# A change to a kernel

A Trainium2 kernel in raw Bass. Each change is traced through the code before it is run; then its result is given, and at the end why.

## The inputs

From the reference program:

~~~python
D_MODEL = 1024
BATCH = 1
SEQ = 1024
DEPTH = 2
GRID_W = 64
CTX_LEN = 256
N_MOD = 6
EPS = 1e-6
ROPE_BASE = 10000.0
QBLK = 128
NEG_INF = -1e30
A_HEADS = 12
A_NOPE = 64
A_ROPE = 32
A_QK = A_NOPE + A_ROPE
A_V = 64
A_Q_LORA = 256
A_KV_LORA = 128
A_IN = A_Q_LORA + A_KV_LORA + A_ROPE
B_GROUPS = 4
B_GDIM = 64
B_WIDTH = B_GROUPS * B_GDIM
EVEN_IN = A_IN + B_WIDTH
EVEN_MIX = A_HEADS * A_V + B_WIDTH
C_HEADS = 12
C_KV_HEADS = 4
C_GROUP = C_HEADS // C_KV_HEADS
C_HDIM = 64
C_WINDOW = 128
C_QW = C_HEADS * C_HDIM
C_KW = C_KV_HEADS * C_HDIM
D_GROUPS = 4
D_GDIM = 64
D_WIDTH = D_GROUPS * D_GDIM
D_WINDOWS = (2, 4, 8, 16)
ODD_IN = C_QW + 2 * C_KW + D_WIDTH
ODD_MIX = C_QW + D_WIDTH
D_FF = 2816
CONV_W = 3
N_EVEN = (DEPTH + 1) // 2
N_ODD = DEPTH // 2
kernel_name = 'hybrid_mla_fnet_swa_pool_dit'
_drawn_inputs = setup_inputs
def setup_inputs(seed: int = 0) -> dict:
    key = jax.random.key(seed)
    ks = iter(jax.random.split(key, 32))
    D = D_MODEL
    def nrm(shape, scale):
        return jax.random.normal(next(ks), shape, jnp.float32) * scale
    def gain(shape):
        return 1.0 + nrm(shape, 0.02)
    return {
        'x': nrm((BATCH, SEQ, D), 1.0),
        'c': nrm((BATCH, D), 1.0),
        'ctx': nrm((BATCH, CTX_LEN, D), 1.0),
        'c_ctx': nrm((D,), 1.0),
        'mod_w': nrm((DEPTH, D, N_MOD * D), 0.5 * D ** -0.5),
        'mod_b': nrm((DEPTH, N_MOD * D), 0.01),
        'norm1_g': gain((DEPTH, D)),
        'norm2_g': gain((DEPTH, D)),
        'mla_w_in': nrm((N_EVEN, D, EVEN_IN), D ** -0.5),
        'mla_cq_g': gain((N_EVEN, A_Q_LORA)),
        'mla_ckv_g': gain((N_EVEN, A_KV_LORA)),
        'mla_w_uq': nrm((N_EVEN, A_Q_LORA, A_HEADS * A_QK), A_Q_LORA ** -0.5),
        'mla_w_ukv': nrm((N_EVEN, A_KV_LORA, A_HEADS * (A_NOPE + A_V)), A_KV_LORA ** -0.5),
        'mla_q_g': gain((N_EVEN, A_QK)),
        'mla_k_g': gain((N_EVEN, A_QK)),
        'fnet_w': nrm((N_EVEN, B_GROUPS, B_GDIM, B_GDIM), B_GDIM ** -0.5),
        'even_w_out': nrm((N_EVEN, EVEN_MIX, D), EVEN_MIX ** -0.5),
        'win_w_in': nrm((N_ODD, D, ODD_IN), D ** -0.5),
        'win_q_g': gain((N_ODD, C_HDIM)),
        'win_k_g': gain((N_ODD, C_HDIM)),
        'win_sink': nrm((N_ODD, C_KV_HEADS, C_GROUP), 0.5),
        'pool_w': nrm((N_ODD, D_GROUPS, D_GDIM, D_GDIM), D_GDIM ** -0.5),
        'pool_scale': 0.5 + nrm((N_ODD, D_WIDTH), 0.1),
        'odd_w_out': nrm((N_ODD, ODD_MIX, D), ODD_MIX ** -0.5),
        'ffn_up': nrm((DEPTH, D, 2 * D_FF), D ** -0.5),
        'ffn_conv_w': nrm((DEPTH, CONV_W, 2 * D_FF), CONV_W ** -0.5),
        'ffn_conv_b': nrm((DEPTH, 2 * D_FF), 0.01),
        'ffn_down': nrm((DEPTH, D_FF, D), D_FF ** -0.5),
    }
def setup_inputs(seed=0):
    import zlib
    import numpy as np
    out = dict(_drawn_inputs(seed))
    spreads = {}
    factors = {'ctx': 3.727,
     'mod_b': 4.363,
     'norm1_g': 8.0,
     'norm2_g': 6.51,
     'mla_cq_g': 8.0,
     'mla_ckv_g': 8.0,
     'mla_q_g': 8.0,
     'mla_k_g': 8.0,
     'win_q_g': 8.0,
     'win_k_g': 8.0,
     'win_sink': 8.0,
     'pool_scale': 4.642,
     'ffn_conv_b': 8.0}
    for name, (base, spread) in spreads.items():
        noise = np.random.default_rng([zlib.crc32(name.encode()), seed]).standard_normal(out[name].shape)
        drawn = base * np.exp(spread * noise) if base else spread * noise
        out[name] = __import__('jax').numpy.asarray(drawn.astype(out[name].dtype))
    for name, factor in factors.items():
        out[name] = (out[name] * factor).astype(out[name].dtype)
    return out
~~~

## The kernel

This version passes the check below. Parts that the changes do not touch are left out, as marked.

~~~python
from contextlib import ExitStack
import numpy as np
import concourse.bass as bass
from concourse import mybir
F32 = mybir.dt.float32
BF16 = mybir.dt.bfloat16
F32R = mybir.dt.float32r
ALU = mybir.AluOpType
ACT = mybir.ActivationFunctionType
AX_X = mybir.AxisListType.X
ds = bass.ds
P = 128
D = 1024
KT = D // P
SEQ, CTX = 1024, 256
T = SEQ + CTX
GRID_W = 64
# ... lines 18 to 20 left out
BANK = 512
CH = [(0, 512), (512, 1024), (1024, 1280)]
STREAMS = [(0, SEQ, 0), (SEQ, T, 1)]
A_HEADS, A_NOPE, A_ROPE, A_V = 12, 64, 32, 64
A_QK = A_NOPE + A_ROPE
A_SCALE = A_QK ** -0.5
C_HEADS, C_KV, C_HD = 12, 4, 64
C_GROUP = C_HEADS // C_KV
C_SCALE = C_HD ** -0.5
# ... lines 30 to 32 left out
C_IDENT, C_ONES, C_BONES, C_R0, C_R1, C_SEL, C_GE, C_LE, C_COSC, C_SINC = [i * P for i in range(10)]
N_CONST = 10 * P
(W_MODB, W_NG, W_CQG, W_CKVG, W_G0, W_G1, W_SINK, W_PS, W_FN, W_PW) = np.cumsum(
    [0, 192, 4 * KT * 2, 2, 1, 2, 2, 12, 2, 256]).tolist()
N_SMALL = W_PW + 256
def constants():
# ... lines 39 to 45 left out
        c[64 + m, C_R0 + 64 + m + 16] = 1
    for b in (0, 64):
# ... lines 48 to 54 stand in the diff
    for b in (0, 64):
        c[b:b + 64, C_COSC + b:C_COSC + b + 64] = np.cos(ang) / 256
        c[b:b + 64, C_SINC + b:C_SINC + b + 64] = -np.sin(ang) / 256
    t = np.arange(SEQ)
    def rope(dim):
        n = dim // 4
        inv = np.float32(10000.0) ** (-np.arange(n, dtype=np.float32) / np.float32(n))
        row, col = (t // GRID_W).astype(np.float32), (t % GRID_W).astype(np.float32)
# ... lines 63 to 79 left out
    half = np.array([1, 2, 4, 8])
# ... lines 81 to 84 left out
def program(nc, a, out):
    ctx = ExitStack()
    with ctx:
        def sb(name, shape, dt=F32):
            return ctx.enter_context(nc.sbuf_tensor(name, shape, dt))
# ... lines 90 to 97 left out
        X = sb("X", [P, KT, T])
        cst = sb("cst", [P, N_CONST])
        sml = sb("sml", [P, N_SMALL])
        mod = sb("mod", [P, DEPTH * N_MOD * KT, 2])
        gsc = sb("gsc", [P, DEPTH * 2 * KT, 2])
        eps = sb("eps", [P, 1])
        identb = sb("identb", [P, P], BF16)
# ... lines 105 to 111 stand in the diff
            assert off + n <= BIGN, (off, n)
            v = BIG[:, off:off + n]
            if len(shape) == 2:
                v = v.rearrange("p (x y) -> p x y", x=shape[0])
            if len(shape) == 3:
                v = v.rearrange("p (x y z) -> p x y z", x=shape[0], y=shape[1])
            return v
        def ps(bank, n, rows=slice(0, P)):
            return PS[rows, bank * BANK:bank * BANK + n]
        ident = cst[:, C_IDENT:C_IDENT + P]
        ones = cst[:, C_ONES:C_ONES + P]
        bones = cst[:, C_BONES:C_BONES + P]
        def moda(layer, which, tile, s, n=1):
            return mod[:, ds((layer * N_MOD + which) * KT + tile, n), s]
        def workspace(tag):
            stack = ExitStack()
            return (stack, stack.enter_context(nc.sbuf_tensor("U" + tag, [P, KT, T], F32)),
                    stack.enter_context(nc.sbuf_tensor("BIG" + tag, [P, BIGN], F32)))
# ... lines 130 to 249 left out
        def linear(tag, w, rhs, K, tiles, tokens, woff, take, prefetch=None):
# ... lines 251 to 253 left out
                s = {n: sem(tag + n) for n in ("w0", "w1", "mm0", "mm1", "taken0", "taken1")}
# ... lines 255 to 281 left out
            def take(dve, m, y):
                for lo, hi, v in [x for x in STREAMS if x[0] < tokens]:
                    xs = X[:, ds(m, 1), lo:hi].rearrange("p o n -> p (o n)")
                    op = dve.scalar_tensor_tensor(out=xs, in0=y[:, lo:hi], scalar=moda(layer, which, m, v), in1=xs,
                                                  op0=ALU.mult, op1=ALU.add)
                return op
# ... lines 288 to 293 left out
                sq = c2.enter_context(nc.sbuf_tensor(tag + "sq", [P, 2, n], F32))
                lnb = c2.enter_context(nc.sbuf_tensor(tag + "lnb", [P, n], F32))
                tt = c2.enter_context(nc.sbuf_tensor(tag + "tt", [P, 2, n], F32))
                s = {n_: sem(tag + n_) for n_ in ("sq", "acc", "ln", "rinv", "t", "uh", "ul")}
# ... lines 298 to 344 left out
        def ffn(layer, n):
# ... lines 346 to 349 left out
            with ExitStack() as c2:
                def buf(name, shape, dt=F32):
                    return c2.enter_context(nc.sbuf_tensor(tag + name, shape, dt))
# ... lines 353 to 377 left out
                def at_least(eng, name, value):
                    if not (isinstance(value, int) and value <= 0):
                        eng.wait_ge(s[name], value)
# ... lines 381 to 490 left out
                def _(dve):
# ... lines 492 to 496 left out
                    def sides(g, place):
                        t_, kind = PLACES[place]
                        q = 4 * g + place
                        x = (cg, cv)[kind]
                        h = psv(UPB[kind])
                        f = kind * FT + 2 * g + t_
                        dve.wait_ge(s["cen"], q + 1)
                        for lo, hi, _ in streams:
                            op = dve.scalar_tensor_tensor(out=x[:, lo + 1:hi], in0=h[:, lo:hi - 1],
                                                          scalar=cw[:, ds(f, 1), 0], in1=x[:, lo + 1:hi],
                                                          op0=ALU.mult, op1=ALU.add)
                        op.then_inc(s["left"], 1)
                        dve.wait_ge(s["left"], q + 1)
                        for lo, hi, _ in streams:
                            op = dve.scalar_tensor_tensor(out=x[:, lo:hi - 1], in0=h[:, lo + 1:hi],
                                                          scalar=cw[:, ds(f, 1), 2], in1=x[:, lo:hi - 1],
                                                          op0=ALU.mult, op1=ALU.add)
                        op.then_inc(s["conv"], 1)
# ... lines 515 to 526 left out
                    def add(g):
                        at_least(dve, "acc", NO * g)
                        for r, (m, c) in enumerate(outs):
                            lo, hi = chunks[c]
                            dve.wait_ge(s["y"], NO * g + r + 1)
                            dve.scalar_tensor_tensor(out=X[:, m, lo:hi], in0=ps(DNB[r % 2], hi - lo),
                                                     scalar=moda(layer, 5, m, 0 if lo < SEQ else 1), in1=X[:, m, lo:hi],
# ... lines 534 to 542 stand in the diff
                        low(g, 3)
# ... lines 544 to 554 left out
        O_H = KT * T
        O_A = O_H + 6 * T
        MIX = big(O_MIX, KT, T)
        H = big(O_H, 6, T)
        def copy_take(dst, tokens):
            def take(dve, m, y):
                return dve.tensor_copy(dst[:, ds(m, 1), :tokens].rearrange("p o n -> p (o n)"), y)
            return take
        V0 = U[:, :, :].rearrange("p k n -> p (k n)")[:, 0:10 * A_HEADS * 65]\
# ... lines 564 to 698 left out
        def heads0():
            o = O_A
            def take(*shape):
                nonlocal o
                v = big(o, *shape)
                o += int(np.prod(shape))
                return v
            qa = [take(T) for _ in range(2)]
            ka = [take(T) for _ in range(2)]
            vs = [take(10, 65) for _ in range(2)]
            wq = [take(256) for _ in range(2)]
# ... lines 710 to 733 stand in the diff
                        eng.wait_ge(s[name], value)
# ... lines 735 to 743 left out
                def _(sp):
                    sp.dma_start(rope[0:A_QK], a["rope0"]).then_inc(s["tab"], 16)
                    def load(p, b):
                        sp.dma_start(wq[b], a["wqk0"][ds(p, 1)].rearrange("o p n -> (o p) n")).then_inc(s[f"w{b}"], 16)
                    load(0, 0)
                    load(1, 1)
                    with sp.Fori(0, 5) as i:
                        sp.wait_ge(s["raw"], 12 * i + 6)
                        load(2 * i + 2, 0)
                        sp.wait_ge(s["raw"], 12 * i + 12)
# ... lines 754 to 768 stand in the diff
                            pool.wait_ge(s["out"], 6 * p + w + 1)
# ... lines 770 to 777 stand in the diff
                        kt, c = units[u]
                        lo, hi = CH[c]
                        at_least(pe, "P", NU * h + u - 1)
                        if u == 0:
                            pe.wait_ge(s["mr"], h + 1)
                        pe.matmul(ps(u % 2, hi - lo), ka[b][0:97, kt * P:(kt + 1) * P], qa[b][0:97, lo:hi],
                                  start=True, stop=True).then_inc(s["S"], 1)
                    def pv(h, b, u):
                        kt, c = units[u]
                        lo, hi = CH[c]
# ... lines 788 to 798 stand in the diff
                        mm.then_inc(s["bc"], 1)
                    def project(p, b, use, w):
                        lo, hi = CH[w % 3]
# ... lines 802 to 808 stand in the diff
                        else:
# ... lines 810 to 812 left out
                        mm.then_inc(s["raw"], 1)
                    def squares(p, w):
# ... lines 815 to 824 stand in the diff
                                project(p, b, use, n)
                            if n:
                                squares(p, n - 1)
# ... lines 828 to 844 stand in the diff
                                mm = pe.matmul(ps(RB + n // 4, BANK, slice(96, 97))[:, (n % 4) * P:(n % 4 + 1) * P],
# ... lines 846 to 855 stand in the diff
                                step(*step_of(u), h + 1, 1 - b, use)
# ... lines 857 to 887 stand in the diff
                        act.wait_ge(s["nt"], 6 * p + w + 1)
                        at_least(act, "rinv", 6 * p + w)
                        act.activation(lnb[0:96, :n], ps(NB, n, slice(0, 96)), ACT.Ln, bias=eps[0:96, 0:1],
                                       scale=1.0 / A_QK).then_inc(s["ln"], 1)
                        act.wait_ge(s["ln"], 6 * p + w + 1)
                        act.activation(ps(NB, n, slice(0, 96)), lnb[0:96, :n], ACT.Exp, scale=-0.5)\
                            .then_inc(s["rinv"], 1)
                    def step(kind, n, p, b):
# ... lines 896 to 900 left out
                        if kind == "row":
# ... lines 902 to 973 stand in the diff
                        step(*step_of(u), 1, 1)
                    with dve.Fori(0, 5) as i:
                        finish(2 * i, i, 0)
                        for u in range(NU):
                            step(*step_of(u), 2 * i + 2, 0)
                        finish(2 * i + 1, i, 1)
# ... lines 980 to 986 stand in the diff
        latent_norms()
# ... lines 988 to 995 left out
        MIX1 = big(0, KT, SEQ)
# ... lines 997 to 1081 left out
        def heads1():
            o = O_B
            def take(*shape):
                nonlocal o
                v = big(o, *shape)
                o += int(np.prod(shape))
                return v
# ... lines 1089 to 1092 left out
            raw = [take(BANK) for _ in range(2)]
            sq = [take(BANK) for _ in range(2)]
            t1 = take(BANK)
            lnb = take(BANK)
            rope = take(2, T)
            qb = [take(SEQ // 2).bitcast(BF16) for _ in range(C_GROUP)]
            kb = take(T // 2).bitcast(BF16)
# ... lines 1100 to 1107 stand in the diff
            NU = len(units)
            NS = 6 + 8 * C_GROUP + C_GROUP
# ... lines 1110 to 1112 left out
            prods = [(0, 0), (0, 1), (0, 2), (1, 0), (1, 1)]
            NW = len(prods)
# ... lines 1115 to 1122 stand in the diff
                        eng.wait_ge(s[name], value)
                def everywhere(stepper, attend, begin, end):
                    for n in range(NS):
                        stepper(n, 0)
                    for g in range(C_KV):
                        for j in range(C_GROUP):
                            for u in range(NU):
                                begin(g, j, u)
                                if g + 1 < C_KV and (j, u) in step_at:
# ... lines 1132 to 1137 stand in the diff
                    for g in range(C_KV):
                        for n in range(2):
                            at_least(sp, "raw", NW * (g - 1) + (3 if n == 0 else 5) if g else 0)
                            sp.dma_start(wt[n], a["wqk1"][2 * g + n].rearrange("p (k n) -> p k n", k=KT))\
# ... lines 1142 to 1147 stand in the diff
                    for g in range(C_KV):
                        b = g % 2
# ... lines 1150 to 1162 left out
                def _(pe):
                    spreads = 0
                    def qk(g, j, u):
                        kt, q0, q1 = units[u]
                        n = (q1 - q0) * P
                        U_ = NU * (C_GROUP * g + j) + u
                        at_least(pe, "P", U_ - 1)
                        if u == 0:
                            pe.wait_ge(s["mr"], C_GROUP * g + j + 1)
                        ends = [(kt - 1 >= q0 and kt < 8, 0, 0), (kt + 1 < q1 and kt < 8, n - P, 1)]
                        last = [e for e in ends if e[0]]
                        mm = pe.matmul(ps(u % 2, n), ka[g % 2][0:65, kt * P:(kt + 1) * P],
                                       qa[g % 2][j][0:65, q0 * P:q1 * P], start=True, stop=not last)
                        for e in last:
                            mm = pe.matmul(ps(u % 2, n)[:, e[1]:e[1] + P], identb[:, :], maskb[:, e[2], :],
                                           start=False, stop=(e is last[-1]))
                        mm.then_inc(s["S"], 1)
                    def pv(g, j, u):
# ... lines 1181 to 1188 stand in the diff
                                mm = pe.matmul(ps(2 + c, BANK, slice(0, 65))[:, (lo - 4 * c) * P:(hi - 4 * c) * P],
                                               V1[:, kt, g, :], pr[u % 2][:, (lo - q0) * P:(hi - q0) * P],
                                               start=(kt == 8), stop=(kt == (4 if c == 0 else 7)))
                        mm.then_inc(s["PV"], 1)
                    def spread(idx, G):
                        nonlocal spreads
                        at_least(pe, "rawc", NW * G + min(idx, NW))
# ... lines 1196 to 1205 stand in the diff
                        at_least(pe, "fin", spreads)
# ... lines 1207 to 1224 left out
                        if 6 <= n < 6 + 8 * C_GROUP:
# ... lines 1226 to 1239 left out
                            mm.then_inc(s["mx"], 1)
                        if n >= 6 + 8 * C_GROUP:
                            j = n - 6 - 8 * C_GROUP
                            pe.wait_ge(s["mn"], C_GROUP * G + j + 1)
                            at_least(pe, "mr", C_GROUP * G + j)
                            for m in range(8):
                                mm = pe.matmul(ps(RB + m // 4, BANK, slice(64, 65))[:, (m % 4) * P:(m % 4 + 1) * P],
# ... lines 1247 to 1256 stand in the diff
                    pe.wait_ge(s["tab"], 16)
                    pe.wait_ge(s["one"], 2)
# ... lines 1259 to 1261 left out
                def _(act):
                    def step(n, G):
# ... lines 1264 to 1269 left out
                            act.activation(raw[n % 2][:, :m], ps(RB, m), ACT.Copy).then_inc(s["rawc"], 1)
                            act.wait_ge(s["rawc"], NW * G + n + 1)
                            act.activation(sq[n % 2][:, :m], raw[n % 2][:, :m], ACT.Square).then_inc(s["sq"], 1)
                        if 0 < n < NW + 1:
# ... lines 1274 to 1281 left out
                            act.activation(ps(NB, m), lnb[:, :m], ACT.Exp, scale=-0.5).then_inc(s["rinv"], 1)
                        if n >= 6 + 8 * C_GROUP:
                            j = n - 6 - 8 * C_GROUP
                            act.wait_ge(s["mrow"], C_GROUP * G + j + 1)
                            act.activation(qa[G % 2][j][64:65, :], PS[64:65, RB * BANK:RB * BANK + SEQ], ACT.Copy)\
                                .then_inc(s["mr"], 1)
                    def attend(g, j, u):
                        _, q0, q1 = units[u]
                        n = (q1 - q0) * P
                        U_ = NU * (C_GROUP * g + j) + u
# ... lines 1292 to 1305 stand in the diff
                    def finish():
# ... lines 1307 to 1323 stand in the diff
                            w = n - 1
# ... lines 1325 to 1328 left out
                            dve.wait_ge(s["sq"], q + 1)
# ... lines 1330 to 1336 left out
                            dve.tensor_tensor(T_, T_, rope[:, 1, lo:hi], ALU.mult).then_inc(s["ts"], 1)
                            dve.wait_ge(s["ts"], q + 1)
                            dve.tensor_tensor(t1[:, :m], t1[:, :m], T_, ALU.add).then_inc(s["ta"], 1)
# ... lines 1340 to 1367 left out
                    def begin(g, j, u):
                        if u == 2 and (g or j):
                            finish()
# ... lines 1371 to 1457 left out
~~~

## The check

Each version is built for the chip and then run in the instruction-level simulator with its race detector on. The run must end, and the outputs must be finite and agree with the reference within bounds. A version can fail by a data race, a semaphore race, a deadlock, NaN or inf, wrong values, a read of memory that it has not written, or a refusal by the build. The simulator fills memory that was never written with NaN and refuses most reads of bytes that still belong to an earlier tile. The race detector takes semaphore waits and drains, with what follows from them, as order. Queue order serves between TensorE's matmuls and transposes, except in the row-tile case below; on another engine it does not order a compute instruction's write after an earlier compute instruction's read, whatever the distance. It also counts as data races, when nothing orders them, two engines on one PSUM bank and 32-partition quadrant, reads included; two matmuls from different row tiles of one tiling mode into one bank and quadrant; and two Pool instructions in which different Q7 cores both read or both write the same 16 partitions, the cores being counted from each operand's start partition. A wait on an engine's compute instruction covers its earlier compute instructions. Most reads of SBUF or PSUM bytes last written under another tensor's name are refused, padding included.

## Change 1, to the kernel above

~~~diff
--- before.py
+++ after.py
@@ -48,7 +48,7 @@
         for m in range(32):
             c[b + m + 32, C_R1 + b + m] = -1
             c[b + m, C_R1 + b + m + 32] = 1
-    c[64, C_SEL:C_SEL + 64] = 1
+    c[64, C_SEL:C_SEL + 64] = c[96, C_SEL:C_SEL + 64] = 1
     c[:, C_GE:C_GE + P] = np.where(i[None, :] >= i[:, None], 0, MASKED)
     c[:, C_LE:C_LE + P] = np.where(i[None, :] <= i[:, None], 0, MASKED)
     ang = 2 * np.pi * np.outer(np.arange(64), np.arange(64)) / 64
@@ -105,7 +105,7 @@
         maskb = sb("maskb", [P, 2, P], BF16)
         rot0 = sb("rot0", [A_QK, 2, A_QK])
         rot1 = sb("rot1", [P, 2, P])
-        BIGN = 33200
+        BIGN = 33590
         PS = ctx.enter_context(nc.psum_tensor("PS", [P, 8 * BANK], F32))
         def big(off, *shape):
             n = int(np.prod(shape))
@@ -534,9 +534,9 @@
                                                      op0=ALU.mult, op1=ALU.add).then_inc(s["acc"], 1)
                     def group(g, before, after):
                         low(g, 1)
-                        sides(g, 0)
                         if before:
                             add(g - 1)
+                        sides(g, 0)
                         low(g, 2)
                         sides(g, 1)
                         product(g, 0)
@@ -710,24 +710,28 @@
             pr = [take(BANK) for _ in range(2)]
             raw = [take(BANK) for _ in range(2)]
             sq = [take(BANK) for _ in range(2)]
+            kx = take(T)
+            sk = take(T)
             t1 = take(BANK)
             lnb = take(BANK)
-            mc = take(10)
+            mc = take(26)
             mcb = take(6).bitcast(BF16)
+            o65 = take(T)
             rope = H[:, 4:6, :]
+            lnr = H[:, 3, :]
             Uf = U[:, :, :].rearrange("p k n -> p (k n)")
             qb = Uf[:, 7800:7800 + T // 2].bitcast(BF16)
             kb = Uf[:, 7800 + T // 2:7800 + T].bitcast(BF16)
-            o65 = big(o, T) if o + T <= BIGN else None
             NU = 22
             units = [(kt, c) for kt in range(10) for c in (0, 1)] + [(8, 2), (9, 2)]
-            assert o65 is not None
+            NM = 26
+            LAST = A_HEADS - 1
             RB, NB, TB = 5, 6, 7
             with ExitStack() as c2:
                 s = {n: sem("h0_" + n) for n in
-                     ("tab", "w0", "w1", "one", "S", "P", "PV", "raw", "rawc", "sq", "nt", "ln", "kr", "rinv",
-                      "t1", "ts", "ta", "out", "cast", "vs", "mx", "mc", "mn", "mrow", "mr", "o", "bc",
-                      "rs", "fin")}
+                     ("tab", "w0", "w1", "one", "zero", "kr", "krc", "krt", "krm", "S", "P", "PV", "raw", "rawc",
+                      "sq", "nt", "ln", "rinv", "t1", "ts", "ta", "out", "cast", "vs", "mx", "mc", "mn", "mrow",
+                      "mr", "o", "bc", "lnr", "rs", "fin")}
                 block = c2.enter_context(nc.Block())
                 def at_least(eng, name, value):
                     if not (isinstance(value, int) and value <= 0):
@@ -754,15 +758,17 @@
                         load(2 * i + 3, 1)
                 @block.gpsimd
                 def _(pool):
+                    pool.memset(sk[0:64, :], 0.0).then_inc(s["zero"], 1)
+                    pool.wait_ge(s["zero"], 1)
                     for b in range(2):
                         pool.memset(ka[b][96:97, :], 1.0).then_inc(s["one"], 1)
                     pool.wait_ge(s["one"], 2)
-                    def prep(p, b):
+                    for p in range(A_HEADS):
+                        b = p % 2
                         at_least(pool, "cast", 6 * p)
                         at_least(pool, "PV", NU * (p - 1))
-                        pool.tensor_copy(vs[b], V0[:, :, ds(p, 1), :].rearrange("p t o d -> p t (o d)"))\
-                            .then_inc(s["vs"], 1)
-                        at_least(pool, "mx", 9 * p)
+                        pool.tensor_copy(vs[b], V0[:, :, p, :]).then_inc(s["vs"], 1)
+                        at_least(pool, "mx", NM * p)
                         for w in range(6):
                             lo, hi = CH[w % 3]
                             src, dst = (ka[b], kb) if w < 3 else (qa[b], qb)
@@ -770,8 +776,6 @@
                             if w == 0:
                                 pool.wait_ge(s["vs"], p + 1)
                             pool.tensor_copy(dst[0:A_QK, lo:hi], src[0:A_QK, lo:hi]).then_inc(s["cast"], 1)
-                    for p in range(A_HEADS):
-                        prep(p, p % 2)
                 @block.tensor
                 def _(pe):
                     def qk(h, b, u):
@@ -788,11 +792,12 @@
                         pe.wait_ge(s["P"], NU * h + u + 1)
                         if u == 0:
                             pe.wait_ge(s["vs"], h + 1)
-                            at_least(pe, "o", h)
+                        if u in (0, 1, 20):
+                            at_least(pe, "o", 3 * h - 2 + c)
                         pe.matmul(ps(2 + c, hi - lo, slice(0, 65)), vs[b][:, kt, :], pr[u % 2][:, :hi - lo],
                                   start=(kt == (8 if c == 2 else 0)), stop=(kt == 9)).then_inc(s["PV"], 1)
                     def spread(h):
-                        pe.wait_ge(s["o"], h + 1)
+                        pe.wait_ge(s["o"], 3 * h + 3)
                         for n, (lo, hi) in enumerate(CH):
                             mm = pe.matmul(ps(RB + n, hi - lo, slice(0, 64)), cst[0:65, C_SEL:C_SEL + 64],
                                            o65[0:65, lo:hi], start=True, stop=True)
@@ -802,7 +807,7 @@
                         if w == 0:
                             pe.wait_ge(s[f"w{b}"], 16 * use + 16)
                             at_least(pe, "fin", p - 1)
-                        at_least(pe, "rawc", 6 * p + w)
+                        at_least(pe, "sq", 6 * p + w)
                         if w < 3:
                             mm = pe.matmul(ps(RB, hi - lo, slice(0, 64)), wq[b][:, 192:256], H[:, 2, lo:hi],
                                            start=True, stop=True)
@@ -815,10 +820,13 @@
                         lo, hi = CH[w % 3]
                         pe.wait_ge(s["sq"], 6 * p + w + 1)
                         at_least(pe, "out", 6 * p + w)
-                        pe.matmul(ps(NB, hi - lo, slice(0, A_QK)), ones[0:A_QK, 0:A_QK], sq[w % 2][0:A_QK, :hi - lo],
-                                  start=True, stop=True)
-                        pe.matmul(ps(TB, hi - lo, slice(0, A_QK)), rot0[:, 0 if w >= 3 else 1, :],
-                                  raw[w % 2][0:A_QK, :hi - lo], start=True, stop=True).then_inc(s["nt"], 1)
+                        src = sk[0:A_QK, lo:hi] if w < 3 else sq[w % 2][0:A_QK, :hi - lo]
+                        mm = pe.matmul(ps(NB, hi - lo, slice(0, A_QK)), ones[0:A_QK, 0:A_QK], src,
+                                       start=True, stop=True)
+                        if 3 <= w < 5:
+                            mm = pe.matmul(ps(TB, hi - lo, slice(0, A_QK)), rot0[:, 0, :],
+                                           raw[w % 2][0:A_QK, :hi - lo], start=True, stop=True)
+                        mm.then_inc(s["nt"], 1)
                     def step(kind, n, p, b, use):
                         if kind == "prep":
                             if n < 6:
@@ -828,17 +836,15 @@
                         if kind == "max" and n < 8:
                             if n == 0:
                                 pe.wait_ge(s["cast"], 6 * p + 6)
-                            at_least(pe, "mc", 9 * p + n)
                             for c, (lo, hi) in enumerate(CH):
-                                mm = pe.matmul(ps(RB + c, hi - lo), qb[0:A_QK, n * P:(n + 1) * P],
-                                               kb[0:A_QK, lo:hi], start=True, stop=True)
-                            mm.then_inc(s["mx"], 1)
+                                at_least(pe, "mc", NM * p + max(3 * n + c - 2, 0))
+                                pe.matmul(ps(RB + c, hi - lo), qb[0:A_QK, n * P:(n + 1) * P],
+                                          kb[0:A_QK, lo:hi], start=True, stop=True).then_inc(s["mx"], 1)
                         if kind == "max" and n == 8:
-                            pe.wait_ge(s["mc"], 9 * p + n)
                             for c in range(2):
-                                mm = pe.matmul(ps(RB + c, CTX), qb[0:A_QK, SEQ + c * P:SEQ + (c + 1) * P],
-                                               kb[0:A_QK, SEQ:T], start=True, stop=True)
-                            mm.then_inc(s["mx"], 1)
+                                pe.wait_ge(s["mc"], NM * p + 3 * n + c - 2)
+                                pe.matmul(ps(RB + c, CTX), qb[0:A_QK, SEQ + c * P:SEQ + (c + 1) * P],
+                                          kb[0:A_QK, SEQ:T], start=True, stop=True).then_inc(s["mx"], 1)
                         if kind == "row":
                             pe.wait_ge(s["mn"], p + 1)
                             for n in range(10):
@@ -846,10 +852,11 @@
                                                mcb[:, n:n + 1], identb[:, :], start=True, stop=True)
                             mm.then_inc(s["mrow"], 1)
                     def head(h, b, use, prep, before):
-                        qk(h, b, 0)
                         for u in range(NU):
                             if u + 1 < NU:
                                 qk(h, b, u + 1)
+                            elif prep:
+                                qk(h + 1, 1 - b, 0)
                             if u == 1 and before:
                                 spread(h - 1)
                             if prep:
@@ -857,31 +864,43 @@
                             pv(h, b, u)
                     pe.wait_ge(s["tab"], 16)
                     pe.wait_ge(s["one"], 2)
+                    for c, (lo, hi) in enumerate(CH):
+                        pe.wait_ge(s["kr"], 1)
+                        pe.wait_ge(s["zero"], 1)
+                        mm = pe.matmul(ps(RB + c, hi - lo, slice(0, A_QK)), rot0[:, 1, :], sk[0:A_QK, lo:hi],
+                                       start=True, stop=True)
+                    mm.then_inc(s["krm"], 1)
+                    pe.wait_ge(s["krc"], 3)
                     for u in range(NU):
                         step(*step_of(u), 0, 0, 0)
+                    qk(0, 0, 0)
                     head(0, 0, 0, True, False)
                     with pe.Fori(0, 5) as i:
                         head(2 * i + 1, 1, i + 1, True, True)
                         head(2 * i + 2, 0, i + 1, True, True)
-                    head(11, 1, 0, False, True)
-                    spread(11)
+                    head(LAST, 1, 0, False, True)
+                    spread(LAST)
                 @block.scalar
                 def _(act):
                     def project(p, w):
                         lo, hi = CH[w % 3]
                         n = hi - lo
                         act.wait_ge(s["raw"], 6 * p + w + 1)
-                        at_least(act, "nt", 6 * p + w - 1)
-                        at_least(act, "t1", 6 * p + w - 1)
                         if w < 3:
-                            act.activation(raw[w % 2][0:64, :n], ps(RB, n, slice(0, 64)), ACT.Copy).then_inc(s["rawc"], 1)
-                            act.activation(raw[w % 2][64:96, :n], H[0:32, 3, lo:hi], ACT.Copy).then_inc(s["kr"], 1)
+                            at_least(act, "out", 6 * p)
+                            act.activation(kx[0:64, lo:hi], ps(RB, n, slice(0, 64)), ACT.Copy,
+                                           scale=sml[0:64, W_G0 + 1:W_G0 + 2]).then_inc(s["rawc"], 1)
+                            act.activation(sk[0:64, lo:hi], ps(RB, n, slice(0, 64)), ACT.Square).then_inc(s["sq"], 1)
                         else:
-                            act.activation(raw[w % 2][0:96, :n], ps(RB, n, slice(0, 96)), ACT.Copy).then_inc(s["rawc"], 1)
-                        act.wait_ge(s["rawc"], 6 * p + w + 1)
-                        if w < 3:
-                            act.wait_ge(s["kr"], 3 * p + w + 1)
-                        act.activation(sq[w % 2][0:96, :n], raw[w % 2][0:96, :n], ACT.Square).then_inc(s["sq"], 1)
+                            at_least(act, "nt", 6 * p + w - 1)
+                            if w == 3:
+                                at_least(act, "out", 6 * p)
+                            if w == 5:
+                                act.wait_ge(s["t1"], 2 * p + 1)
+                            act.activation(raw[w % 2][0:96, :n], ps(RB, n, slice(0, 96)), ACT.Copy)\
+                                .then_inc(s["rawc"], 1)
+                            act.activation(sq[w % 2][0:96, :n], ps(RB, n, slice(0, 96)), ACT.Square)\
+                                .then_inc(s["sq"], 1)
                     def inverse(p, w):
                         lo, hi = CH[w % 3]
                         n = hi - lo
@@ -902,72 +921,113 @@
                             act.wait_ge(s["mrow"], p + 1)
                             act.activation(qa[b][96:97, :], PS[96:97, RB * BANK:RB * BANK + T], ACT.Copy)\
                                 .then_inc(s["mr"], 1)
-                    def head(h, b, prep):
+                    def exps(h, u):
+                        lo, hi = CH[units[u][1]]
+                        act.wait_ge(s["S"], NU * h + u + 1)
+                        at_least(act, "PV", NU * h + u - 1)
+                        act.activation(pr[u % 2][:, :hi - lo], ps(u % 2, hi - lo), ACT.Exp, scale=A_SCALE)\
+                            .then_inc(s["P"], 1)
+                    def inverse_sum(h):
+                        act.wait_ge(s["bc"], h + 1)
+                        at_least(act, "rs", h)
+                        r = PS[0:64, RB * BANK:RB * BANK + T]
+                        act.activation(lnr[0:64, :], r, ACT.Ln).then_inc(s["lnr"], 1)
+                        act.wait_ge(s["lnr"], h + 1)
+                        act.activation(r, lnr[0:64, :], ACT.Exp, scale=-1.0).then_inc(s["rs"], 1)
+                    def head(h, b, prep, before):
                         for u in range(NU):
-                            lo, hi = CH[units[u][1]]
-                            act.wait_ge(s["S"], NU * h + u + 1)
-                            at_least(act, "PV", NU * h + u - 1)
-                            act.activation(pr[u % 2][:, :hi - lo], ps(u % 2, hi - lo), ACT.Exp, scale=A_SCALE)\
-                                .then_inc(s["P"], 1)
+                            if u + 1 < NU:
+                                exps(h, u + 1)
+                            elif prep:
+                                exps(h + 1, 0)
+                            if u == 1 and before:
+                                inverse_sum(h - 1)
                             if prep:
                                 step(*step_of(u), h + 1, 1 - b)
                         act.wait_ge(s["PV"], NU * h + NU)
                         at_least(act, "fin", h)
-                        act.activation(o65[0:65, :], PS[0:65, 2 * BANK:2 * BANK + T], ACT.Copy).then_inc(s["o"], 1)
+                        for c, (lo, hi) in enumerate(CH):
+                            act.activation(o65[0:65, lo:hi], ps(2 + c, hi - lo, slice(0, 65)), ACT.Copy)\
+                                .then_inc(s["o"], 1)
+                    act.wait_ge(s["zero"], 1)
+                    act.activation(sk[64:96, :], H[0:32, 3, :], ACT.Copy).then_inc(s["kr"], 1)
+                    act.wait_ge(s["krm"], 1)
+                    act.wait_ge(s["krt"], 1)
+                    act.activation(sk[64:96, :], H[0:32, 3, :], ACT.Square).then_inc(s["krc"], 1)
+                    act.wait_ge(s["krc"], 3)
                     for u in range(NU):
                         step(*step_of(u), 0, 0)
-                    head(0, 0, True)
+                    exps(0, 0)
+                    head(0, 0, True, False)
                     with act.Fori(0, 5) as i:
-                        head(2 * i + 1, 1, True)
-                        head(2 * i + 2, 0, True)
-                    head(11, 1, False)
+                        head(2 * i + 1, 1, True, True)
+                        head(2 * i + 2, 0, True, True)
+                    head(LAST, 1, False, True)
+                    inverse_sum(LAST)
                 @block.vector
                 def _(dve):
                     def finish(h, tile, half):
-                        dve.wait_ge(s["bc"], h + 1)
-                        r = PS[0:64, RB * BANK:RB * BANK + T]
-                        dve.reciprocal(r, r).then_inc(s["rs"], 1)
                         dve.wait_ge(s["rs"], h + 1)
                         dve.tensor_tensor(MIX[64 * half:64 * half + 64, ds(tile, 1), :].rearrange("p o n -> p (o n)"),
-                                          o65[0:64, :], r, ALU.mult).then_inc(s["fin"], 1)
+                                          o65[0:64, :], PS[0:64, RB * BANK:RB * BANK + T], ALU.mult)\
+                            .then_inc(s["fin"], 1)
                     def unit(p, b, w):
                         lo, hi = CH[w % 3]
                         n = hi - lo
-                        g = sml[0:96, W_G0 + (0 if w >= 3 else 1):W_G0 + (1 if w >= 3 else 2)]
-                        dst = qa[b] if w >= 3 else ka[b]
+                        g = sml[0:96, W_G0:W_G0 + 1]
+                        norm_ = ps(NB, n, slice(0, 96))
+                        if w < 3:
+                            dve.wait_ge(s["rinv"], 6 * p + w + 1)
+                            dve.tensor_tensor(ka[b][0:96, lo:hi], kx[0:96, lo:hi], norm_, ALU.mult)\
+                                .then_inc(s["out"], 1)
+                            return
+                        x = raw[w % 2][0:96, :n]
+                        if w == 5:
+                            dve.wait_ge(s["rinv"], 6 * p + w + 1)
+                            dve.scalar_tensor_tensor(out=qa[b][0:96, lo:hi], in0=x, scalar=g, in1=norm_,
+                                                     op0=ALU.mult, op1=ALU.mult).then_inc(s["out"], 1)
+                            return
+                        v = 2 * p + w - 3
                         dve.wait_ge(s["sq"], 6 * p + w + 1)
                         at_least(dve, "out", 6 * p + w)
-                        dve.scalar_tensor_tensor(out=t1[0:96, :n], in0=raw[w % 2][0:96, :n], scalar=g,
+                        dve.scalar_tensor_tensor(out=t1[0:96, :n], in0=x, scalar=g,
                                                  in1=rope[0:96, 0, lo:hi], op0=ALU.mult, op1=ALU.mult)\
                             .then_inc(s["t1"], 1)
                         dve.wait_ge(s["nt"], 6 * p + w + 1)
                         T_ = ps(TB, n, slice(0, 96))
                         dve.tensor_tensor(T_, T_, rope[0:96, 1, lo:hi], ALU.mult).then_inc(s["ts"], 1)
-                        dve.wait_ge(s["ts"], 6 * p + w + 1)
+                        dve.wait_ge(s["ts"], v + 1)
                         dve.tensor_tensor(t1[0:96, :n], t1[0:96, :n], T_, ALU.add).then_inc(s["ta"], 1)
-                        dve.wait_ge(s["ta"], 6 * p + w + 1)
+                        dve.wait_ge(s["ta"], v + 1)
                         dve.wait_ge(s["rinv"], 6 * p + w + 1)
-                        dve.tensor_tensor(dst[0:96, lo:hi], t1[0:96, :n], ps(NB, n, slice(0, 96)), ALU.mult)\
-                            .then_inc(s["out"], 1)
+                        dve.tensor_tensor(qa[b][0:96, lo:hi], t1[0:96, :n], norm_, ALU.mult).then_inc(s["out"], 1)
                     def step(kind, n, p, b):
                         if kind == "prep" and n:
                             unit(p, b, n - 1)
                         if kind == "max":
-                            dve.wait_ge(s["mx"], 9 * p + n + 1)
-                            if n == 0:
-                                at_least(dve, "mn", p)
-                            if n < 8:
-                                op = dve.reduce_max(mc[:, n:n + 1], PS[:, RB * BANK:RB * BANK + T], AX_X)
-                            else:
-                                op = dve.reduce_max(
-                                    mc[:, 8:10], PS[:, RB * BANK:(RB + 2) * BANK].rearrange("p (x y) -> p x y", x=2)
-                                    [:, :, 0:CTX], AX_X)
-                            op.then_inc(s["mc"], 1)
+                            for c, (lo, hi) in enumerate(CH if n < 8 else CH[2:] * 2):
+                                r = 3 * n + c
+                                dve.wait_ge(s["mx"], NM * p + r + 1)
+                                if r == 0:
+                                    at_least(dve, "mn", p)
+                                dve.reduce_max(mc[:, r:r + 1], ps(RB + c, hi - lo), AX_X).then_inc(s["mc"], 1)
                         if kind == "row":
-                            dve.wait_ge(s["mc"], 9 * p + 9)
+                            dve.wait_ge(s["mc"], NM * p + NM)
                             at_least(dve, "mrow", p)
-                            dve.tensor_scalar(mcb[:, 0:10], mc, -1.0, None, ALU.mult).then_inc(s["mn"], 1)
+                            dve.tensor_reduce(mcb[:, 0:8], mc[:, 0:24].rearrange("p (x y) -> p x y", y=3), AX_X,
+                                              ALU.max, negate=True)
+                            dve.tensor_scalar(mcb[:, 8:10], mc[:, 24:26], -1.0, None, ALU.mult).then_inc(s["mn"], 1)
                     dve.wait_ge(s["tab"], 16)
+                    dve.wait_ge(s["kr"], 1)
+                    dve.scalar_tensor_tensor(out=kx[64:96, :], in0=sk[64:96, :], scalar=sml[64:96, W_G0 + 1:W_G0 + 2],
+                                             in1=rope[64:96, 0, :], op0=ALU.mult, op1=ALU.mult).then_inc(s["krt"], 1)
+                    dve.wait_ge(s["krm"], 1)
+                    T_ = PS[64:96, RB * BANK:RB * BANK + T]
+                    dve.tensor_tensor(T_, T_, rope[64:96, 1, :], ALU.mult).then_inc(s["krc"], 1)
+                    dve.wait_ge(s["krt"], 1)
+                    dve.wait_ge(s["krc"], 1)
+                    dve.tensor_tensor(kx[64:96, :], kx[64:96, :], T_, ALU.add).then_inc(s["krc"], 1)
+                    dve.wait_ge(s["krc"], 3)
                     for u in range(NU):
                         step(*step_of(u), 0, 0)
                     for u in range(NU):
@@ -980,7 +1040,7 @@
                         for u in range(NU):
                             step(*step_of(u), 2 * i + 3, 1)
                     finish(10, 5, 0)
-                    finish(11, 5, 1)
+                    finish(LAST, 5, 1)
         mods()
         norm(0, 0, T)
         linear("in0_", a["w_in0"], U, KT, 6, T, O_A, copy_take(H, T))
@@ -1100,8 +1160,8 @@
             mc = take(C_GROUP * 8)
             mcb = take(C_GROUP * 4).bitcast(BF16)
             s8 = take(C_HEADS)
-            o65 = take(SEQ)
-            es = X[64:65, 0:4, SEQ:T]
+            o97 = take(SEQ)
+            lnr = take(SEQ)
             RB, NB, TB = 5, 6, 7
             WIN = [(max(t - 1, 0), min(t + 2, 8)) for t in range(8)]
             units = [(8, 0, 4), (8, 4, 8), (9, 0, 4), (9, 4, 8)] + [(t, *WIN[t]) for t in range(8)]
@@ -1115,8 +1175,8 @@
             with ExitStack() as c2:
                 s = {n: sem("h1_" + n) for n in
                      ("tab", "w0", "w1", "one", "s8", "S", "P", "PV", "raw", "rawc", "sq", "nt", "ln", "rinv",
-                      "t1", "ts", "ta", "out", "cast", "mx", "mc", "mn", "mrow", "mr", "o", "es", "os", "bc",
-                      "rs", "fin")}
+                      "t1", "ts", "ta", "out", "cast", "mx", "mc", "mn", "mrow", "mr", "o", "es", "zero",
+                      "bc", "lnr", "rs", "fin")}
                 block = c2.enter_context(nc.Block())
                 def at_least(eng, name, value):
                     if value > 0:
@@ -1132,6 +1192,9 @@
                                     stepper(step_at[j, u], g + 1)
                                 attend(g, j, u)
                             end(g, j)
+                def following(g, j, u):
+                    n = NU * (C_GROUP * g + j) + u + 1
+                    return (n // NU // C_GROUP, n // NU % C_GROUP, n % NU) if n < NU * C_HEADS else None
                 @block.sync
                 def _(sp):
                     sp.dma_start(rope, a["rope1"]).then_inc(s["tab"], 16)
@@ -1142,6 +1205,8 @@
                                 .then_inc(s[f"w{n}"], 16)
                 @block.gpsimd
                 def _(pool):
+                    pool.memset(o97[64:97, :], 0.0).then_inc(s["zero"], 1)
+                    pool.wait_ge(s["zero"], 1)
                     for b in range(2):
                         pool.memset(ka[b][64:65, :], 1.0).then_inc(s["one"], 1)
                     pool.wait_ge(s["one"], 2)
@@ -1181,8 +1246,8 @@
                         kt, q0, q1 = units[u]
                         U_ = NU * (C_GROUP * g + j) + u
                         pe.wait_ge(s["P"], U_ + 1)
-                        if u == 0:
-                            at_least(pe, "o", C_GROUP * g + j)
+                        if u < 2:
+                            at_least(pe, "o", 2 * (C_GROUP * g + j) - 1 + u)
                         for c in range(2):
                             lo, hi = max(q0, 4 * c), min(q1, 4 * c + 4)
                             if lo < hi:
@@ -1196,10 +1261,11 @@
                         at_least(pe, "out", NW * G + min(max(idx - 1, 0), NW))
                         at_least(pe, "mc", 8 * C_GROUP * G + min(max(idx - 6, 0), 8 * C_GROUP))
                         at_least(pe, "mr", C_GROUP * G + max(idx - 6 - 8 * C_GROUP, 0))
-                        pe.wait_ge(s["os"], spreads + 1)
+                        pe.wait_ge(s["o"], 2 * spreads + 2)
+                        pe.wait_ge(s["es"], spreads + 1)
                         for c in range(2):
-                            mm = pe.matmul(ps(RB + c, BANK, slice(0, 64)), cst[0:65, C_SEL:C_SEL + 64],
-                                           o65[0:65, c * BANK:(c + 1) * BANK], start=True, stop=True)
+                            mm = pe.matmul(ps(RB + c, BANK, slice(0, 64)), cst[0:97, C_SEL:C_SEL + 64],
+                                           o97[0:97, c * BANK:(c + 1) * BANK], start=True, stop=True)
                         mm.then_inc(s["bc"], 1)
                         spreads += 1
                     def step(n, G):
@@ -1247,10 +1313,10 @@
                                                mcb[:, 8 * j + m:8 * j + m + 1], identb[:, :], start=True, stop=True)
                             mm.then_inc(s["mrow"], 1)
                     def begin(g, j, u):
-                        if u == 0:
-                            qk(g, j, 0)
-                        if u + 1 < NU:
-                            qk(g, j, u + 1)
+                        if (g, j, u) == (0, 0, 0):
+                            qk(0, 0, 0)
+                        if following(g, j, u):
+                            qk(*following(g, j, u))
                         if u == 2 and (g or j):
                             G = g + 1
                             spread(sum(pl < (j, u) for pl in places) if G < C_KV else 0, G)
@@ -1292,14 +1358,32 @@
                         act.wait_ge(s["S"], U_ + 1)
                         at_least(act, "PV", U_ - 1)
                         act.activation(pr[u % 2][:, :n], ps(u % 2, n), ACT.Exp, scale=C_SCALE).then_inc(s["P"], 1)
+                    def begin(g, j, u):
+                        if (g, j, u) == (0, 0, 0):
+                            attend(0, 0, 0)
+                        if following(g, j, u):
+                            attend(*following(g, j, u))
+                        if u == 2 and (g or j):
+                            inverse_sum(C_GROUP * g + j - 1)
+                    def inverse_sum(h):
+                        act.wait_ge(s["bc"], h + 1)
+                        at_least(act, "rs", h)
+                        r = PS[0:64, RB * BANK:RB * BANK + SEQ]
+                        act.activation(lnr[0:64, :], r, ACT.Ln).then_inc(s["lnr"], 1)
+                        act.wait_ge(s["lnr"], h + 1)
+                        act.activation(r, lnr[0:64, :], ACT.Exp, scale=-1.0).then_inc(s["rs"], 1)
                     def end(g, j):
                         h = C_GROUP * g + j
                         act.wait_ge(s["PV"], NU * (h + 1))
                         at_least(act, "fin", h)
-                        act.activation(o65[0:65, :], PS[0:65, 2 * BANK:2 * BANK + SEQ], ACT.Copy).then_inc(s["o"], 1)
-                        act.activation(es, qa[g % 2][j][64:65, :].rearrange("p (x y) -> p x y", x=4), ACT.Exp,
-                                       scale=C_SCALE, bias=sml[64:65, W_SINK + h:W_SINK + h + 1]).then_inc(s["es"], 1)
-                    everywhere(step, attend, lambda g, j, u: None, end)
+                        for c in range(2):
+                            act.activation(o97[0:65, c * BANK:(c + 1) * BANK], ps(2 + c, BANK, slice(0, 65)), ACT.Copy)\
+                                .then_inc(s["o"], 1)
+                        act.activation(o97[96:97, :], qa[g % 2][j][64:65, :], ACT.Exp, scale=C_SCALE,
+                                       bias=sml[64:65, W_SINK + h:W_SINK + h + 1]).then_inc(s["es"], 1)
+                    act.wait_ge(s["zero"], 1)
+                    everywhere(step, lambda g, j, u: None, begin, end)
+                    inverse_sum(C_HEADS - 1)
                 @block.vector
                 def _(dve):
                     heads = 0
@@ -1307,17 +1391,10 @@
                         nonlocal heads
                         h = heads
                         heads += 1
-                        dve.wait_ge(s["o"], h + 1)
-                        dve.wait_ge(s["es"], h + 1)
-                        row = o65[64:65, :].rearrange("p (x y) -> p x y", x=4)
-                        dve.tensor_tensor(row, row, es, ALU.add).then_inc(s["os"], 1)
-                        dve.wait_ge(s["bc"], h + 1)
-                        r = PS[0:64, RB * BANK:RB * BANK + SEQ]
-                        dve.reciprocal(r, r).then_inc(s["rs"], 1)
                         dve.wait_ge(s["rs"], h + 1)
                         half = 64 * (h % 2)
-                        dve.tensor_tensor(MIX1[half:half + 64, h // 2, :], o65[0:64, :], r, ALU.mult)\
-                            .then_inc(s["fin"], 1)
+                        dve.tensor_tensor(MIX1[half:half + 64, h // 2, :], o97[0:64, :],
+                                          PS[0:64, RB * BANK:RB * BANK + SEQ], ALU.mult).then_inc(s["fin"], 1)
                     def step(n, G):
                         b = G % 2
                         if 0 < n < NW + 1:
~~~

### Trace

1. The hunks in order.
   - Constants: row 96 of `C_SEL` is set as well as row 64.
   - `BIGN` goes from 33200 to 33590.
   - FFN `group`: `add(g - 1)` moves ahead of `sides(g, 0)`.
   - heads0 buffers: adds `kx`, `sk` and `lnr = H[:, 3, :]`, widens `mc` to 26 columns and makes `o65` a `take(T)`. New semaphores are `zero`, `krc`, `krt`, `krm`, `lnr`.
   - heads0 Pool: memset of `sk[0:64]`, inlined loop, `mx` counted by 26.
   - heads0 PE: `o` by 3 per head, `sq` in place of `rawc`, norms from `sk`, max per bank, `qk` one head ahead, a prologue into banks 5 to 7.
   - heads0 ACT: scaled copy to `kx`, squares from PSUM, Ln/Exp inverse, a prologue on `kr`/`krc`.
   - heads0 DVE: shorter `unit`, reduce per bank, a prologue on `krt`/`krc`.
   - heads1: `o97`, `lnr`, per-bank `o`, sink row on partition 96, lookahead by `following`.

2. `C_SEL`. heads0 uses `cst[0:65, ...]`, so row 96 is outside it. heads1 uses rows 0:97 against `o97[0:97]`. Row 64 carries the sum, row 96 the sink term, and rows 65 to 95 have a zero selector. Pool's memset of `o97[64:97]` makes those rows finite. ACT waits `zero` before writing. The sum reaches all 64 outputs.

3. Space in BIG. `O_A = 10240 + 7680 = 17920`. heads0 takes 5120 (qa, ka), 1300 (vs), 512 (wq), 1024 each for pr, raw and sq, 2560 (kx, sk), 512 + 512, 26, 6 and 1280, in all 14900. The end is 32820, under 33590. For SBUF the printed parts per partition are X 40960, U 40960, BIG 134360, cst 5120, sml 789*4 = 3156, mod 768, gsc 256, eps about 32, identb 256, maskb 512, rot0 768, rot1 1024. That is 228172 against 229376 active bytes. The Trainium skill takes 16 KiB off for descriptor scratch, yet the version before, at about 226612, builds. Some allocations are left out, so 1204 bytes of slack is not proved, but nothing printed exceeds the space.

4. FFN order. `add(g - 1)` touches X and banks `DNB`. `sides(g, 0)` touches `cg`/`cv` and `UPB`. Each keeps its own waits (`acc`, `y`, `cen`, `left`). Could moving `add` ahead make a cycle? It waits on `y` of group g-1, whose product inputs are finished in g-1. The PE order is left out, so that part stays open at low weight.

5. heads0 K path. `kx[0:64]` is K times gain and `kx[64:96]` is the roped key, both then multiplied by the inverse norm. The prologue matmul uses `rot0[:, 1, :]` over `sk[0:96]`. Rows 0:64 are zeros from Pool (`zero` waited) and rows 64:96 come from ACT (`kr` waited). Only output rows 64:96 are read. The rope gain was already absent from this operand in the old matmul, so the value agrees. The rewrite of `sk[64:96]` with squares waits `krm` (PE read) and `krt` (DVE read). That access closes.

6. The prologue semaphore `krc`. Its increments are:
   - ACT: `act.activation(sk[64:96, :], H[0:32, 3, :], ACT.Square).then_inc(s["krc"], 1)`, after `krm >= 1` and `krt >= 1`.
   - DVE: `dve.tensor_tensor(T_, T_, rope[64:96, 1, :], ALU.mult).then_inc(s["krc"], 1)`, after `krm >= 1`.
   - DVE: the final add, also plus 1.

   The total is 3. PE, ACT and DVE each wait for 3 at the end, and 3 needs all of them, so those waits are unambiguous.

7. Is the wait between the two DVE instructions equally good? It reads `dve.wait_ge(s["krt"], 1)`, then `dve.wait_ge(s["krc"], 1)`, and the add then reads `T_`. With `krm` = 1 and `krt` = 1, ACT's Square and DVE's mult are both eligible at once. Nothing orders one before the other. Over 1280 columns either may end first. If ACT's ends first, `krc` is 1 while the mult is still writing banks 5 to 7, and the add passes. If the mult ends first, the wait means what was intended. One threshold can thus be met by two different increments.

8. Could DVE queue order make this harmless? The Trainium skill states that back-to-back Vector operations do not make a same-engine read-after-write safe without a semaphore. The tail of `T_` could be stale, and the check counts only waits and drains as order. The `krt` wait covers the earlier multiply into `kx`, which was issued before the PSUM mult, so it says nothing about `T_`. No drain stands between. The wait is ambiguous on every schedule, since ACT's increment depends on nothing of DVE's beyond `krt`.

9. Remaining heads0 loops. In `project`, at head 0, w = 0, `sk[0:64]` is overwritten after `krc >= 3`, so PE's prologue read is done. At head p, `out >= 6p` covers the earlier norm reads, since each `out` follows `rinv`, `ln` and `nt`. PE overwrites RB after `sq >= 6p + w`, and ACT's earlier copy is covered by the later instruction's increment. For w = 5 the write to `raw[1]` must follow the DVE read of w = 3: `t1 >= 2p + 1` is that unit's count. `raw[0]` at w = 4 follows the previous head's reads through `out >= 6p`, awaited at w = 3.

10. Max counts. Rows 0 to 7 give 24 and row 8 gives 2, in all 26. At n = 1, c = 0 the bank 5 matmul needs `mc >= 1`, the reduce of that bank. At n = 8, c = 0 it waits 22, the reduce r = 21 of bank 5, and c = 1 waits 23, bank 6. These agree. `mcb` is written by two instructions in disjoint columns, and the increment on the second covers both.

11. `o` counts. Unit 0 of head h waits `3h - 2`, chunk 0 of head h-1. Unit 1 waits `3h - 1` and unit 20 waits `3h`. `spread` waits `3h + 3`. `lnr` in `H[:, 3, :]` is first written after ACT's own `krc >= 3`, past both key reads. The `rs` chain orders Exp before the DVE product, and `lnr`'s next write follows `rs >= h`.

12. heads1. `o` is 2 per head, PE waits `2h - 1` and `2h`, and `spread` waits `2 * spreads + 2` and `es`. The last `following` returns None at 144. ACT reads the row of `qa` at partition 64 and writes partition 96, both legal starts.

13. Weighing. Most of the new pipeline counts correctly, and the space sum is a small doubt. The `krc >= 1` wait comes at the start of heads0 and is certain: ACT's and DVE's increments are unordered and either meets it. Its consequence would be unordered access to `T_`, but the ambiguous wait itself is the first thing to be met. The forecast is a semaphore race.

Verdict before the run: it fails with a semaphore race (chance of passing: 6 in 100).

### Result

The version failed with a semaphore race.

~~~text
SemaphoreRace: DVE (I-2762) waits for semaphore $150 h0_krc >= 1, which can be met by DVE (I-2759) (incremented it to 1) and also by Activation (I-2070) (incremented it to 2): on hardware the wait may pass after either.
~~~

## Trying a fix

Step 7 found this: DVE I-2762 is the add's wait `h0_krc >= 1`, I-2759 the PSUM multiply, and Activation I-2070 the Square. A repair can order the Square's increment behind the multiply's; one wait on Activation does that and leaves the total of 3.

~~~diff
--- before.py
+++ after.py
@@ -954,4 +954,5 @@
                     act.wait_ge(s["krm"], 1)
                     act.wait_ge(s["krt"], 1)
+                    act.wait_ge(s["krc"], 1)
                     act.activation(sk[64:96, :], H[0:32, 3, :], ACT.Square).then_inc(s["krc"], 1)
                     act.wait_ge(s["krc"], 3)
~~~

Activation's Square now follows the multiply's increment, which the DVE wait counts, so it can no longer meet that wait. The DVE add is likewise ordered after the count that Activation awaits. The multiply needs only `krm`, so no cycle arises, and `krc` still ends at 3. The remaining risk is a later fault that this one hid, in the left-out FFN order or the lookahead in heads0 and heads1. Chance of passing: 77 in 100.

The patched version passed the check.

The run confirms that the wait is unambiguous and that no hidden fault shows in the simulator; the patched version was not run on a chip. The patch cures the fault with slightly more order than needed: the Square now waits for the multiply, whose bytes it does not share, so their overlap is given up. A semaphore of its own for the multiply would keep it, with the waits for `krc >= 3` lowered to 2; that form was not run. No hunk was tested alone.

## Why change 1 failed

For a wait for at least a count, an increment that it did not count is safe when ordered after the wait or after the counted increments, and races when it is ordered after neither and can help meet the wait in place of a counted one; the check's message applies this rule. Before the change each `T_` multiply raised `ts`, shown only with DVE's own increments, and DVE waited on it before the add.

On a chip the wait may pass early as well: if the Square ends first, no wait holds the add until the multiply has completed, and the Trainium skill (VectorE: DVE Perf Modes) says that the drain does not make a same-engine read-after-write safe. No run shows wrong values there.

The trace in hindsight. The forecast of the trace was right. Step 7 decided it, by asking which increment meets `krc >= 1`; step 6 had listed the three increments, and step 8 excluded DVE queue order as a defence. Recounts agree: the heads0 end at 32820, 26 maxima per head, `o` by 3 and by 2, and 144 units in heads1. The patched version keeps `BIGN` at 33590, so the space doubt of step 3, which rested on left-out allocations, closes. The FFN order of step 4, which rested on left-out PE lines, passes in the simulator. The trace named no second fault, and the run showed none.

To carry over. When several producers raise one semaphore, check each wait below the full total: an increment that the wait does not count, but that can help meet it in place of a counted one, must be ordered after the wait or after the increments that it counts. Otherwise the wait does not guard the intended producer.
